# A change to a kernel

A Trainium2 kernel in Tile. Each change is traced through the code before it is run; then its result is given, and at the end why.

## The inputs

From the reference program:

~~~python
D_MODEL = 1024
BATCH = 1
SEQ = 512
DEPTH = 1
DEC_BATCH = 1
DEC_SEQ = 32
PAST_LEN = 1024
CHUNK = 64
Q_BLOCK = 128
DIFF_HEADS = 4
HEAD_DIM = 64
DIFF_WIDTH = DIFF_HEADS * 2 * HEAD_DIM
GMLP_GROUPS = 4
GMLP_CHUNK = 128
GMLP_GROUP_DIM = 128
GMLP_WIDTH = GMLP_GROUPS * GMLP_GROUP_DIM
MIX_WIDTH = DIFF_WIDTH + GMLP_WIDTH
IN_COLS = 3 * DIFF_WIDTH + 2 * GMLP_WIDTH
D_FF = 2816
N_MEM = 256
MEM_HEADS = 4
MEM_HEAD_DIM = D_MODEL // MEM_HEADS
LN_EPS = 1e-5
ALPHA = (2 * DEPTH) ** 0.25
BETA = (8 * DEPTH) ** -0.25
kernel_name = "hybrid_diffattn_gmlp_macaron_deepnorm_stream_step"
F32 = jnp.float32
_first_inputs = setup_inputs
_narrow_inputs = setup_inputs
~~~

The reference program's inputs, by name, type and shape:

~~~text
x_prompt: float32 [1, 512, 1024]
x_sample: float32 [1, 32, 1024]
cache_k: float32 [1, 1, 1024, 4, 2, 64]
cache_v: float32 [1, 1, 1024, 4, 128]
cache_mem_k: float32 [1, 1, 256, 4, 256]
cache_mem_v: float32 [1, 1, 256, 4, 256]
mem_prompt: float32 [1, 256, 1024]
ffn1_w_gu: float32 [1, 1024, 5632]
ffn1_w_down: float32 [1, 2816, 1024]
ln1_g: float32 [1, 1024]
ln1_b: float32 [1, 1024]
w_in: float32 [1, 1024, 2560]
lambda_q1: float32 [1, 64]
lambda_k1: float32 [1, 64]
lambda_q2: float32 [1, 64]
lambda_k2: float32 [1, 64]
subln_g: float32 [1, 128]
gmlp_ln_g: float32 [1, 512]
gmlp_ln_b: float32 [1, 512]
gmlp_ws: float32 [1, 4, 128, 128]
gmlp_bs: float32 [1, 4, 128]
w_out: float32 [1, 1024, 1024]
ln2_g: float32 [1, 1024]
ln2_b: float32 [1, 1024]
cross_wq: float32 [1, 1024, 1024]
cross_wk: float32 [1, 1024, 1024]
cross_wv: float32 [1, 1024, 1024]
cross_wo: float32 [1, 1024, 1024]
ln3_g: float32 [1, 1024]
ln3_b: float32 [1, 1024]
ffn2_w_gu: float32 [1, 1024, 5632]
ffn2_w_down: float32 [1, 2816, 1024]
ln4_g: float32 [1, 1024]
ln4_b: float32 [1, 1024]
~~~

## The kernel

This version passes the check below. Parts that the changes do not touch are left out, as marked.

~~~python
import math
from contextlib import ExitStack
import concourse.bass as bass
import concourse.tile as tile
from concourse import mybir
from concourse.masks import make_identity
from concourse._compat import with_exitstack
F32 = mybir.dt.float32
F32R = mybir.dt.float32r
I32 = mybir.dt.int32
AF = mybir.ActivationFunctionType
ALU = mybir.AluOpType
AX = mybir.AxisListType
P = 128
D_MODEL = 1024
NK = 8
NP_TOK = 512
NS_TOK = 32
T = NP_TOK + NS_TOK
HALF = 272
HALVES = ((0, HALF), (HALF, T))
TOK_TILES = ((0, 128), (128, 128), (256, 128), (384, 128), (512, 32))
PIECES = ((0, 6), (6, 14), (14, 22))
HEADS = 4
HD = 64
PAST = 1024
NMEM = 256
ALPHA = 2.0 ** 0.25
LAM_INIT = 0.2
EPS = 1e-5
SLOPES = [2.0 ** (-2 * (h + 1)) for h in range(HEADS)]
CH = 1024
def stream_order():
    order = []
    def ffn(tag):
        for lo, hi in PIECES:
            for m in range(lo, hi):
                order.append((tag + "g", m))
                order.append((tag + "u", m))
# ... lines 40 to 49 stand in the diff
    order.extend(("wv", i) for i in range(8))
    order.extend(("wk", m) for m in range(NK))
    order.extend(("wq", m) for m in range(NK))
    order.extend(("cmk", i) for i in range(2))
    order.extend(("cmv", i) for i in range(2))
    order.extend(("wo", m) for m in range(NK))
    ffn("ffn2")
    return order
def stream_size(e):
    return (e[2] - e[1]) * P if e[0].endswith("d") else CH
@with_exitstack
def layer_kernel(ctx, tc, d):
    nc = tc.nc
    V, S, G, PE, DMA = nc.vector, nc.scalar, nc.gpsimd, nc.tensor, nc.sync
    cnt = [0]
    def nm(s):
        cnt[0] += 1
        return f"{s}_{cnt[0]}"
    gp = ctx.enter_context(tc.tile_pool(name="gp", bufs=1))
    wp = ctx.enter_context(tc.tile_pool(name="wp", bufs=1))
    acc_pool = ctx.enter_context(tc.tile_pool(name="accp", bufs=2, space=bass.MemoryType.PSUM))
    aux_pool = ctx.enter_context(tc.tile_pool(name="auxp", bufs=4, space=bass.MemoryType.PSUM))
    def acc():
        return acc_pool.tile([P, 2, 512], F32, tag="acc", name=nm("acc"))
    def aux():
        return aux_pool.tile([P, 512], F32, tag="aux", name=nm("aux"))
    def t1(dt=F32):
        return gp.tile([P, HALF], dt, tag="t1", name=nm("t1"), bufs=10)
    def tiny(w=8, dt=F32):
        return gp.tile([P, w], dt, tag="tiny", name=nm("tiny"), bufs=24)
    order = stream_order()
# ... lines 81 to 97 left out
    def emit_split(upto):
        while state["split"] < min(upto, len(order)):
# ... lines 100 to 105 left out
            else:
                hi = wp.tile([P, CH], F32R, tag="whi", name=nm("whi"), bufs=4)
                lo = wp.tile([P, CH], F32R, tag="wlo", name=nm("wlo"), bufs=4)
# ... lines 109 to 114 left out
    def chunks(key, n=1, ahead=1):
        i = state["next"]
        assert order[i][0] == key, (order[i], key)
        state["next"] = i + n
        emit_raw(i + n + 2)
        emit_split(i + n + ahead)
        return [split.pop(j) for j in range(i, i + n)]
    def mm3(ps, cols, wh, wl, xh, xl, first, last):
        for p_, (a, b) in zip(ps, cols):
            PE.matmul(p_, lhsT=wh, rhs=xh[:, a:b], start=first, stop=False)
        for p_, (a, b) in zip(ps, cols):
            PE.matmul(p_, lhsT=wh, rhs=xl[:, a:b], start=False, stop=False)
        for p_, (a, b) in zip(ps, cols):
            PE.matmul(p_, lhsT=wl, rhs=xh[:, a:b], start=False, stop=last)
    def proj(ps, cols, ch, xh, xl, nk):
        wh, wl = ch
        for k in range(nk):
            ks = slice(k * P, (k + 1) * P)
            mm3(ps, cols, wh[:, ks], wl[:, ks], xh[k], xl[k], k == 0, k == nk - 1)
    def const(shape, dt=F32, name=None):
        return gp.tile(shape, dt, name=nm(name or "const"))
    lnp = const([P, 64], name="lnp")
    XH = [gp.tile([P, T], F32R, name=nm("xh")) for _ in range(NK)]
    XL = [gp.tile([P, T], F32R, name=nm("xl")) for _ in range(NK)]
    D = [gp.tile([P, T], F32, name=nm("res")) for _ in range(NK)]
    emit_raw(1)
    for k in range(NK):
        DMA.dma_start(out=D[k], in_=d["xT"][k])
        if k == 0:
            emit_raw(2)
    DMA.dma_start(out=lnp, in_=d["lnp"])
    for k in range(NK):
        S.activation(XH[k], D[k], AF.Copy)
# ... lines 148 to 155 stand in the diff
    G.memset(ones128, 1.0 / 128.0)
    c1024 = const([P, 1], name="c1024")
    G.memset(c1024, 1.0 / 1024.0)
    def rsqrt_cols(v, n, w=P):
        nv, y, t = tiny(), tiny(8, I32), tiny()
        V.tensor_scalar(out=nv[:w, :n], in0=v[:w, :n], scalar1=-0.5, scalar2=None, op0=ALU.mult)
        V.tensor_scalar(
            out=y[:w, :n], in0=v[:w, :n].bitcast(I32), scalar1=-0.5, scalar2=1597463007.0,
            op0=ALU.mult, op1=ALU.add,
        )
        yf = y[:w, :n].bitcast(F32)
        for _ in range(3):
            V.tensor_tensor(out=t[:w, :n], in0=yf, in1=nv[:w, :n], op=ALU.mult)
            V.tensor_tensor(out=t[:w, :n], in0=t[:w, :n], in1=yf, op=ALU.mult)
            y2 = tiny()
            V.scalar_tensor_tensor(
                out=y2[:w, :n], in0=t[:w, :n], scalar=1.5, in1=yf, op0=ALU.add, op1=ALU.mult
            )
            yf = y2[:w, :n]
        return yf
    class PostNorm:
# ... lines 177 to 183 stand in the diff
            dm = D[m][:, a:b]
            V.scalar_tensor_tensor(out=dm, in0=dm, scalar=self.alpha, in1=ps, op0=ALU.mult, op1=ALU.add)
            if m == 0:
                sp = aux()
                PE.matmul(sp[:, :n], lhsT=ones128, rhs=dm, start=True, stop=True)
                self.shift[hf] = sp
            V.tensor_tensor(out=dm, in0=dm, in1=self.shift[hf][:, :n], op=ALU.subtract)
            sq = t1()
# ... lines 192 to 224 stand in the diff
                out=v[:, :nt], in0=q, scalar=EPS, in1=mm[:, :nt], op0=ALU.add, op1=ALU.subtract
            )
            r = rsqrt_cols(v, nt)
            nb = tiny()
            V.scalar_tensor_tensor(
                out=nb[:, :nt], in0=mu, scalar=-1.0, in1=r, op0=ALU.mult, op1=ALU.mult
            )
            out = []
            for col in (r, nb):
                dg = t1()
# ... lines 235 to 241 stand in the diff
                PE.matmul(bp[:, :n], lhsT=ones, rhs=dg, start=True, stop=True)
                out.append(bp)
            R = out[0]
            B = t1()
            S.activation(B, out[1][:, :n], AF.Copy)
            for m in range(NK):
                dm = D[m][:, a:b]
                gi = self.idx * 16 + m
                gc, bc = lnp[:, gi : gi + 1], lnp[:, gi + 8 : gi + 9]
                V.tensor_tensor(out=dm, in0=dm, in1=R[:, :n], op=ALU.mult)
# ... lines 252 to 276 left out
    def both(ch, xh, xl, nk):
        ps = acc()
        proj([ps[:, 0, :HALF], ps[:, 1, :HALF]], HALVES, ch, xh, xl, nk)
        return ps[:, :, :HALF]
    def first_four(keys, xh, xl):
        chs, pss = [], []
        for hf in range(2):
            for j in range(4):
                if hf == 0:
                    chs.append(chunks(keys[j])[0])
                if j % 2 == 0:
                    pss.append(acc())
                proj([pss[-1][:, j % 2, :HALF]], [HALVES[hf]], chs[j], xh, xl, NK)
                yield j, hf, pss[-1][:, j % 2, :HALF]
    def v3(t_):
        return t_.rearrange("p (h n) -> p h n", n=HALF)
    def ffn(tag, ln, split_start):
        with tc.tile_pool(name=nm("ffn"), bufs=1) as fp:
            H_bufs = 16
            def gate_up(hh, hl, pg, pu):
                n = hh.shape[1]
                sg, ht = (fp.tile([P, T], F32, tag="ft", name=nm("ft"), bufs=6) for _ in range(2))
                sv, hv = (t_[:, :n].rearrange("p (h n) -> p h n", n=HALF) for t_ in (sg, ht))
# ... lines 300 to 303 left out
            for pi, (lo, hi) in enumerate(PIECES):
                hhs, hls = [], []
                for m in range(lo, hi):
                    hhs.append(fp.tile([P, T], F32R, tag="H", name=nm("H"), bufs=H_bufs))
                    hls.append(fp.tile([P, T], F32R, tag="H", name=nm("H"), bufs=H_bufs))
# ... lines 309 to 324 left out
                nk = hi - lo
                if pi < len(PIECES) - 1:
                    for m in range(NK):
                        ps = both(chunks(tag + "d")[0], hhs, hls, nk)
                        V.scalar_tensor_tensor(
                            out=v3(D[m]), in0=v3(D[m]), scalar=ALPHA if pi == 0 else 1.0, in1=ps,
                            op0=ALU.mult, op1=ALU.add,
                        )
                else:
                    proj_into_norm(tag + "d", hhs, hls, nk, ln)
# ... lines 335 to 343 stand in the diff
        def neg_abs(dst, w, pats):
            ti = t2(I32)
            for p0, p1, b_ in pats:
                G.iota(ti[p0:p1, :w], pattern=[[-1, w]], base=b_, channel_multiplier=1)
            V.tensor_copy(dst, ti[:, :w])
            V.scalar_tensor_tensor(out=dst, in0=dst, scalar=-1.0, in1=dst, op0=ALU.mult, op1=ALU.min)
        neg_abs(base, 512, [(0, P, 384)])
        G.memset(base[0:64, 448:512], -1e30)
        for c, w in enumerate((512, 512, NS_TOK)):
            neg_abs(base_s[c], w, [(32 * j, 32 * j + 32, PAST - 512 * c) for j in range(4)])
        lam4 = t1()[:, : 4 * HD]
        DMA.dma_start(out=lam4, in_=d["lam"].partition_broadcast(P))
# ... lines 356 to 366 left out
        V.tensor_tensor(out=nlam, in0=le[:, 1:2], in1=le[:, 0:1], op=ALU.subtract)
        V.tensor_scalar(out=nlam, in0=nlam, scalar1=-LAM_INIT, scalar2=None, op0=ALU.add)
        gcol = mp.tile([P, 1], F32, name="gcol")
        DMA.dma_start(out=gcol, in_=d["subln"])
        V.tensor_scalar(out=gcol, in0=gcol, scalar1=1.0 - LAM_INIT, scalar2=None, op0=ALU.mult)
        cvec = mp.tile([P, 1], F32, name="cvec")
        slope_s = []
        G.memset(cvec, 1.0)
        for j in (1, 3):
            G.tensor_copy(cvec[32 * j : 32 * j + 32], nlam[32 * j : 32 * j + 32])
        for pr in range(2):
            s_ = mp.tile([P, 1], F32, name=f"slope_s{pr}")
# ... lines 379 to 385 stand in the diff
        )
        grow = mp.tile([P, 512], F32, name="grow")
        brow = mp.tile([P, 512], F32, name="brow")
        bsr = mp.tile([P, 4, P], F32, name="bsr")
        DMA.dma_start(out=grow, in_=d["glng"].partition_broadcast(P))
        DMA.dma_start(out=brow, in_=d["glnb"].partition_broadcast(P))
        DMA.dma_start(out=bsr, in_=d["gbs"].partition_broadcast(P))
        wst = t2()
        DMA.dma_start(out=wst, in_=d["gws"])
# ... lines 395 to 399 left out
        wsh = mp.tile([P, 4, P], F32R, name="wsh")
        wsl = mp.tile([P, 4, P], F32R, name="wsl")
        wsf = wst.rearrange("p (g t) -> p g t", g=4)
        S.activation(wsh, wsf, AF.Copy)
        V.tensor_tensor(out=wsl, in0=wsf, in1=wsh.bitcast(F32), op=ALU.subtract)
        O = [mp.tile([P, T], F32, name=nm("o")) for _ in range(HEADS)]
        M = mp.tile([P, 4, T], F32, name="M")
        GT = mp.tile([P, 5, 512], F32, name="GT")
# ... lines 408 to 414 stand in the diff
        def q_out(h, qk, ps, cs):
            qs = 0.125 / SLOPES[h]
            qh, ql = qk[0], qk[1]
            S.activation(v3(qh[:, cs]), ps, AF.Copy, scale=qs)
            V.scalar_tensor_tensor(
                out=v3(ql[:, cs]), in0=ps, scalar=qs, in1=v3(qh[:, cs]).bitcast(F32),
                op0=ALU.mult, op1=ALU.subtract,
            )
        def q_done(h, qk):
            hp = h % 2
            for m in range(2):
                rows = slice(64 * m, 64 * m + 64)
                c = 64 * hp + 32 * m
                for src, dst in zip(qk[:2], QS):
                    G.tensor_copy(dst[rows, hp, c : c + 32], src[rows, NP_TOK:T])
        def split_out(f, hi, lo, ps, cs):
            S.activation(v3(f[:, cs]), ps, AF.Copy)
            V.tensor_copy(hi[:, cs], f[:, cs])
            G.tensor_tensor(out=lo[:, cs], in0=f[:, cs], in1=hi[:, cs].bitcast(F32), op=ALU.subtract)
        def k_done(h, qk, kf):
            DMA.dma_start(out=d["kT"][h], in_=kf)
            kn = [mp.tile([P, NS_TOK], F32R, name=nm("kn"), tag="kn", bufs=4) for _ in range(2)]
# ... lines 437 to 473 stand in the diff
                bst = tiny()
                V.bn_stats(out=bst[:w, :6], in_=GT[:w, tt])
                V.bn_aggr(out=mv[:w, 2 * tt : 2 * tt + 2], in_=bst[:w, :6])
            G.memset(v, 1.0)
            mvv = mv[:, :10].rearrange("p (t s) -> p t s", s=2)
            V.tensor_scalar(out=v[:, :4], in0=mvv[:, :4, 1], scalar1=EPS, scalar2=None, op0=ALU.add)
            V.tensor_scalar(out=v[:NS_TOK, 4:5], in0=mv[:NS_TOK, 9:10], scalar1=EPS, scalar2=None, op0=ALU.add)
            r = rsqrt_cols(v, 5)
            for tt, (a, w) in enumerate(TOK_TILES):
                ge = GT[:w, tt]
# ... lines 484 to 491 left out
                vh, vl = t2(F32R), t2(F32R)
                S.activation(vh[:w], ge, AF.Copy)
                V.tensor_tensor(out=vl[:w], in0=ge, in1=vh[:w].bitcast(F32), op=ALU.subtract)
                pm = aux()
                pmv = pm.rearrange("p (g t) -> p g t", g=4)
                for g in range(4):
                    gs = slice(g * P, (g + 1) * P)
                    PE.matmul(pmv[:, g, :w], lhsT=vh[:w, gs], rhs=wsh[:w, g, :w], start=True, stop=False)
                    PE.matmul(pmv[:, g, :w], lhsT=vh[:w, gs], rhs=wsl[:w, g, :w], start=False, stop=False)
                    PE.matmul(pmv[:, g, :w], lhsT=vl[:w, gs], rhs=wsh[:w, g, :w], start=False, stop=True)
                V.tensor_tensor(out=M[:, :, a : a + w], in0=pmv[:, :, :w], in1=bsr[:, :, :w], op=ALU.add)
        ALL = slice(0, T)
        def head_proj(h):
# ... lines 505 to 526 stand in the diff
                    [mp.tile([P, 2, 256], F32R, tag="aT", name=nm("aT"), bufs=6) for _ in range(hf + 1)]
                    for _ in range(2)
                ]
                for i in (2 * hf, 2 * hf + 1):
                    n = P * (i + 1)
                    sc = [aux(), aux()]
                    for m in range(2):
                        rows = slice(64 * m, 64 * m + 64)
                        qc = slice(i * P, i * P + P)
# ... lines 536 to 539 left out
                    nmx, sm, rc = tiny(), tiny(), tiny()
# ... lines 541 to 545 left out
                    for m in range(2):
                        S.activation(
                            e[m][:, :n], e[m][:, :n], AF.Exp, bias=nmx[:, m : m + 1], scale=-1.0,
                            accum_out=sm[:, m : m + 1],
                        )
                    V.reciprocal(out=rc[:, :2], in_=sm[:, :2])
                    V.tensor_tensor(out=rc[:, 2:3], in0=rc[:, 1:2], in1=nlam, op=ALU.mult)
                    V.tensor_scalar(
                        out=e[0][:, :n], in0=e[0][:, :n], scalar1=rc[:, 0:1], scalar2=None, op0=ALU.mult
                    )
                    V.scalar_tensor_tensor(
# ... lines 557 to 587 stand in the diff
        SW = (512, 512, NS_TOK)
        def sample_scores(pr):
            ck = chunks("ck", 2)
            E = [t2(), t2(), t1()]
            mx = tiny()
            for c, n in enumerate(SW):
                sp = aux()
                for hp in range(2):
# ... lines 596 to 609 left out
            nmx, sm, rc = tiny(), tiny(), tiny()
            V.tensor_reduce(out=nmx[:, :1], in_=mx[:, :3], axis=AX.X, op=ALU.min)
            for c, n in enumerate(SW):
                S.activation(
                    E[c][:, :n], E[c][:, :n], AF.Exp, bias=nmx[:, :1], scale=-1.0, accum_out=sm[:, c : c + 1]
                )
            V.tensor_reduce(out=sm[:, 3:4], in_=sm[:, :3], axis=AX.X, op=ALU.add)
            V.reciprocal(out=rc[:, :1], in_=sm[:, 3:4])
# ... lines 618 to 637 stand in the diff
                S.activation(h_, p_[:w, :n], AF.Copy)
                V.tensor_tensor(out=l_, in0=p_[:w, :n], in1=h_.bitcast(F32), op=ALU.subtract)
# ... lines 640 to 675 stand in the diff
                bp = aux()
                PE.matmul(bp[:, : b - a], lhsT=ones, rhs=dg[:, a:b], start=True, stop=True)
                V.scalar_tensor_tensor(
                    out=O[h][:, a:b], in0=O[h][:, a:b], scalar=gcol, in1=bp[:, : b - a],
                    op0=ALU.mult, op1=ALU.mult,
                )
        def u_proj(g):
# ... lines 683 to 715 stand in the diff
        st1 = sample_scores(1)
        gating()
        u_proj(0)
        u_proj(1)
        sample_pv(1, st1)
        for h in range(2, 4):
            sub_norm(h)
        u_proj(2)
        u_proj(3)
        for k in range(NK):
            src = O[k] if k < 4 else M[:, k - 4]
# ... lines 727 to 729 left out
    with tc.tile_pool(name="cross", bufs=1) as cp:
        def t3(dt=F32):
            return cp.tile([P, 512], dt, tag="t3", name=nm("t3"), bufs=8)
        def ptile():
            return cp.tile([P, 512], F32R, tag="pt", name=nm("pt"), bufs=10)
        def qt():
            return cp.tile([P, T], F32R, tag="cq", name=nm("cq"), bufs=16)
        MTH, MTL = [], []
        mk_mem = chunks("mem", 2)
        for i in range(2):
            raw = mk_mem[i][0]
            for j in range(2):
                a, b = qt(), qt()
                src = raw[:, j * 512 : (j + 1) * 512]
# ... lines 744 to 750 left out
        for c in range(2):
            chs = chunks("wv", 4)
            cs = slice(c * 512, (c + 1) * 512)
            for mt in range(2):
                ps = acc()[:, 0]
                for k in range(NK):
                    wh, wl = (t_[:, (k % 2) * 512 : (k % 2) * 512 + 512] for t_ in chs[k // 2])
                    xh, xl = (t_[k][:, mt * P : (mt + 1) * P] for t_ in (MTH, MTL))
# ... lines 759 to 777 left out
        for t_ in QC:
            G.memset(t_.bitcast(F32), 0.0)
        q = {}
        def q_proj(m):
            qh, ql = qt(), qt()
            ps = both(chunks("wq")[0], XH, XL, NK)
            S.activation(v3(qh), ps, AF.Copy, scale=0.0625)
            V.scalar_tensor_tensor(
                out=v3(ql), in0=ps, scalar=0.0625, in1=v3(qh).bitcast(F32), op0=ALU.mult, op1=ALU.subtract
            )
            h = m // 2
# ... lines 789 to 827 stand in the diff
            for b in range(2):
                a = (2 * hf + b) * P
                for dt_ in range(2):
                    kk = 2 * h + dt_
                    for j, (q_, k_) in enumerate(((0, MKH), (0, MKL), (1, MKH))):
                        PE.matmul(
# ... lines 834 to 841 stand in the diff
            for et in range(2):
                c = h * 256 + et * P
                for mt in range(2):
                    for j, (v_, p_) in enumerate(((MVH, pth), (MVH, ptl), (MVL, pth))):
                        PE.matmul(
                            po[:, et * 256 : (et + 1) * 256], lhsT=v_[mt][:, c : c + P],
                            rhs=p_[:, mt * 256 : (mt + 1) * 256],
                            start=mt == 0 and j == 0, stop=mt == 1 and j == 2,
                        )
            for et in range(2):
                kk = 2 * h + et
                src = po[:, et * 256 : (et + 1) * 256]
                cs = slice(256 * hf, 256 * hf + 256)
                S.activation(XH[kk][:, cs], src, AF.Copy)
                V.tensor_tensor(out=XL[kk][:, cs], in0=src, in1=XH[kk][:, cs].bitcast(F32), op=ALU.subtract)
        def sample_cross_scores():
            cmk = chunks("cmk", 2)
            ps = aux()
            for kk in range(NK):
                ms = slice((kk % 4) * NMEM, (kk % 4 + 1) * NMEM)
                for j, (q_, k_) in enumerate(((0, 0), (0, 1), (1, 0))):
                    PE.matmul(
# ... lines 864 to 871 stand in the diff
            po = aux()
            for kk in range(NK):
                h = kk // 2
                for mt in range(2):
                    for j, (v_, p_) in enumerate(((0, pth), (0, ptl), (1, pth))):
                        PE.matmul(
                            po[:, kk * NS_TOK : (kk + 1) * NS_TOK], lhsT=cmv[mt][v_][:, kk * P : (kk + 1) * P],
                            rhs=p_[:, mt * P + h * NS_TOK : mt * P + (h + 1) * NS_TOK],
                            start=mt == 0 and j == 0, stop=mt == 1 and j == 2,
                        )
            for kk in range(NK):
                src = po[:, kk * NS_TOK : (kk + 1) * NS_TOK]
# ... lines 884 to 889 left out
        for hf in range(2):
# ... lines 891 to 893 left out
        for hf in range(2):
# ... lines 895 to 897 left out
        for hf in range(2):
            cross_values(0, hf)
            cross_scores(2, hf)
        for hf in range(2):
# ... lines 902 to 910 left out
def pack(inputs):
    import numpy as np
    def a(name):
        return np.asarray(inputs[name])
    x = np.concatenate([a("x_prompt")[0], a("x_sample")[0]], 0)
    xT = np.ascontiguousarray(x.T).reshape(NK, P, T)
    def mtile(w, c0):
        k = w.shape[0] // P
# ... lines 919 to 924 stand in the diff
    sq = {"wout": a("w_out")[0], "wk": a("cross_wk")[0], "wq": a("cross_wq")[0], "wo": a("cross_wo")[0]}
    wv = a("cross_wv")[0]
    dff = dn["ffn1"].shape[0]
    ckT = a("cache_k")[0, 0].transpose(1, 2, 3, 0).reshape(HEADS, P, PAST)
    cv = a("cache_v")[0, 0]
    cmkT = a("cache_mem_k")[0, 0].reshape(NMEM, D_MODEL).T.reshape(NK, P, NMEM)
    cmv = a("cache_mem_v")[0, 0].reshape(NMEM, D_MODEL)
    memT = a("mem_prompt")[0].T.reshape(NK, P, NMEM)
    def block(e):
        k = e[0]
        if k.startswith("ffn"):
            f, s = k[:4], k[4]
# ... lines 937 to 944 stand in the diff
            return ktile(wv, 512 * (e[1] // 4), e[1] % 4)
# ... lines 946 to 952 stand in the diff
            return cmkT[4 * e[1] : 4 * e[1] + 4].transpose(1, 0, 2).reshape(P, CH)
        if k == "cmv":
            return cmv[e[1] * P : (e[1] + 1) * P]
        raise KeyError(k)
    ws = np.concatenate([np.ascontiguousarray(block(e)).reshape(-1) for e in stream_order()])
    cols = [a(f"ln{i}_{s}")[0].reshape(NK, P).T for i in (1, 2, 3, 4) for s in "gb"]
    return {
        "xT": xT,
        "ws": ws,
        "lnp": np.ascontiguousarray(np.concatenate(cols, 1)),
        "lam": np.concatenate([a(n)[0] for n in ("lambda_q1", "lambda_k1", "lambda_q2", "lambda_k2")]),
        "subln": np.ascontiguousarray(a("subln_g")[0].reshape(P, 1)),
        "glng": np.ascontiguousarray(a("gmlp_ln_g")[0]),
        "glnb": np.ascontiguousarray(a("gmlp_ln_b")[0]),
        "gbs": np.ascontiguousarray(a("gmlp_bs")[0]),
        "gws": np.ascontiguousarray(a("gmlp_ws")[0].transpose(2, 0, 1).reshape(P, 4 * P)),
    }
# ... lines 970 to 976 stand in the diff
}
def kernel(**inputs):
    import numpy as np
    import concourse.bacc as bacc
    from concourse.bass_utils import run_bass_kernel_spmd as run
    nc = bacc.Bacc("TRN2", target_bir_lowering=False, num_devices=1, dynamic_dma_scratch_size=1024)
# ... lines 983 to 985 left out
        d[name] = nc.dram_tensor(f"in_{name}", arr.shape, mybir.dt.from_np(arr.dtype), kind="ExternalInput").ap()
    for name, shape in OUTS.items():
        d[name] = nc.dram_tensor(f"out_{name}", shape, F32, kind="ExternalOutput").ap()
    with tile.TileContext(nc) as tc:
        layer_kernel(tc, d)
    r = run(nc, [arrays], core_ids=[0])
# ... lines 992 to 998 stand in the diff
        y[:n].reshape(1, n, D_MODEL),
        y[n:].reshape(1, NS_TOK, D_MODEL),
        k[:n].reshape(1, 1, n, HEADS, 2, HD),
        v[:n].reshape(1, 1, n, HEADS, 2 * HD),
        mk.reshape(1, 1, NMEM, HEADS, 256),
        got["mv"].reshape(1, 1, NMEM, HEADS, 256),
        k[n:].reshape(1, 1, NS_TOK, HEADS, 2, HD),
        v[n:].reshape(1, 1, NS_TOK, HEADS, 2 * HD),
        got["vn"].reshape(1, 1, NS_TOK, HEADS, P),
    )
~~~

## The check

Each version is built for the chip and then run in the instruction-level simulator with its race detector on. The run must end, and the outputs must be finite and agree with the reference within bounds. A version can fail by a data race, a semaphore race, a deadlock, NaN or inf, wrong values, a read of memory that it has not written, or a refusal by the build. The simulator fills memory that was never written with NaN and refuses most reads of bytes that still belong to an earlier tile. Tile gives a tile its slot at its first write; tiles of one tag take their slots in the order in which the code first writes them, while other ready work may be reordered; a deadlock over slots is found when the kernel is built.

## Change 1, to the kernel above

~~~diff
--- before.py
+++ after.py
@@ -40,10 +40,10 @@
             for m in range(NK):
                 order.append((tag + "d", lo, hi, m))
     ffn("ffn1")
-    order.extend((("q", 0), ("k", 0), ("v", 0), ("q", 1)))
-    order.extend((("k", 1), ("v", 1), ("gv", 0), ("ck", 0), ("ck", 1)))
-    order.extend((("q", 2), ("k", 2), ("v", 2), ("gv", 1), ("cv", 0), ("cv", 1)))
-    order.extend((("q", 3), ("k", 3), ("v", 3), ("gv", 2), ("gv", 3), ("ck", 2), ("ck", 3)))
+    order.extend((("q", 0), ("k", 0), ("v", 0), ("v", 1)))
+    order.extend((("q", 1), ("k", 1), ("gv", 0), ("gv", 1), ("ck", 0), ("ck", 1)))
+    order.extend((("q", 2), ("k", 2), ("v", 2), ("v", 3), ("cv", 0), ("cv", 1)))
+    order.extend((("q", 3), ("k", 3), ("gv", 2), ("gv", 3), ("ck", 2), ("ck", 3)))
     order.extend((("u", 0), ("u", 1), ("cv", 2), ("cv", 3), ("u", 2), ("u", 3)))
     order.extend(("wout", m) for m in range(NK))
     order.extend(("mem", i) for i in range(2))
@@ -148,8 +148,6 @@
         V.tensor_tensor(out=XL[k], in0=D[k], in1=XH[k].bitcast(F32), op=ALU.subtract)
     identF = const([P, P], name="identF")
     make_identity(nc, identF)
-    identR = const([P, P], F32R, name="identR")
-    G.tensor_copy(identR, identF)
     ones = const([P, P], name="ones")
     G.memset(ones, 1.0)
     ones128 = const([P, P], name="ones128")
@@ -177,7 +175,7 @@
         def __init__(self, idx, alpha=1.0, last=False):
             self.idx, self.alpha, self.last = idx, alpha, last
             self.shift, self.s, self.q = {}, {}, {}
-            self.prev, self.tail = {}, {}
+            self.prev = {}
         def add(self, m, hf, ps):
             a, b = HALVES[hf]
             n = b - a
@@ -192,33 +190,33 @@
             S.activation(sq, dm, AF.Square)
             if m == 0:
                 self.prev[hf] = (dm, sq)
-            elif m == NK - 1:
-                self.tail[hf] = (dm, sq)
             else:
                 if m == 1:
                     self.s[hf], self.q[hf] = t1(), t1()
                     s0, q0 = self.prev.pop(hf)
                 else:
                     s0, q0 = self.s[hf], self.q[hf]
-                G.tensor_tensor(out=self.s[hf], in0=s0, in1=dm, op=ALU.add)
+                eng = V if m == NK - 1 else G
+                eng.tensor_tensor(out=self.s[hf], in0=s0, in1=dm, op=ALU.add)
                 G.tensor_tensor(out=self.q[hf], in0=q0, in1=sq, op=ALU.add)
         def finish(self, hf):
             a, b = HALVES[hf]
             n = b - a
-            starts = (0, 128, HALF - 128)
             nt = 3
             widths = (128, 128, HALF - 256)
             st = aux()
-            for o_, parts in ((0, (self.s[hf], self.tail[hf][0])), (nt, (self.q[hf], self.tail[hf][1]))):
-                for j, c in enumerate(starts):
-                    for i, t_ in enumerate(parts):
-                        PE.matmul(
-                            st[:, o_ + j : o_ + j + 1], lhsT=t_[:, c : c + P], rhs=c1024,
-                            start=i == 0, stop=i == 1,
-                        )
+            for i, t_ in enumerate((self.s[hf], self.q[hf])):
+                for j, w in enumerate(widths):
+                    PE.matmul(
+                        st[:w, 2 * j + i : 2 * j + i + 1], lhsT=t_[:, j * P : j * P + w], rhs=c1024,
+                        start=True, stop=True,
+                    )
             mq = tiny()
-            V.tensor_copy(mq[:, : 2 * nt], st[:, : 2 * nt])
-            mu, q = mq[:, :nt], mq[:, nt : 2 * nt]
+            G.memset(mq, 1.0)
+            V.tensor_copy(mq[:, :4], st[:, :4])
+            V.tensor_copy(mq[: widths[2], 4:6], st[: widths[2], 4:6])
+            mqv = mq[:, :6].rearrange("p (t s) -> p t s", s=2)
+            mu, q = mqv[:, :, 0], mqv[:, :, 1]
             mm, v = tiny(), tiny()
             V.tensor_tensor(out=mm[:, :nt], in0=mu, in1=mu, op=ALU.mult)
             V.scalar_tensor_tensor(
@@ -235,7 +233,7 @@
                 for j in range(nt):
                     w = widths[j]
                     V.tensor_scalar(
-                        out=dg[:, j * P : j * P + w], in0=identF[:, P - w :],
+                        out=dg[:, j * P : j * P + w], in0=identF[:, :w],
                         scalar1=col[:, j : j + 1], scalar2=None, op0=ALU.mult,
                     )
                 bp = aux()
@@ -335,9 +333,9 @@
     ffn("ffn1", PostNorm(0), False)
     with tc.tile_pool(name="mid", bufs=1) as mp:
         def t2(dt=F32):
-            return mp.tile([P, 512], dt, tag="t2", name=nm("t2"), bufs=8)
+            return mp.tile([P, 512], dt, tag="t2", name=nm("t2"), bufs=7)
         def tp(dt=F32):
-            return mp.tile([P, T], dt, tag="tp", name=nm("tp"), bufs=4)
+            return mp.tile([P, T], dt, tag="tp", name=nm("tp"), bufs=3)
         base = mp.tile([P, 512], F32, name="base")
         base_s = [mp.tile([P, 512], F32, name="base_s0"), mp.tile([P, 512], F32, name="base_s1"),
                   mp.tile([P, NS_TOK], F32, name="base_s2")]
@@ -379,7 +377,7 @@
             for j in range(2):
                 G.memset(s_[64 * j : 64 * j + 64], -SLOPES[2 * pr + j])
             slope_s.append(s_)
-        comb = mp.tile([P, 64], F32R, name="comb")
+        comb = mp.tile([P, 64], F32, name="comb")
         idv = identF.rearrange("p (h m q) -> p h m q", h=2, m=2)
         V.tensor_tensor(
             out=comb.rearrange("p (h q) -> p h q", h=2), in0=idv[:, :, 0], in1=idv[:, :, 1], op=ALU.add
@@ -408,7 +406,6 @@
         QS = [mp.tile([P, 2, P], F32R, name=nm("qs")) for _ in range(2)]
         for t_ in QS:
             G.memset(t_.bitcast(F32), 0.0)
-        SV = [[mp.tile([NS_TOK, P], F32R, name=nm("sv")) for _ in range(2)] for _ in range(HEADS)]
         KN, VT = {}, {}
         def qk_tiles():
             return [mp.tile([P, T], F32R, tag="qk", name=nm("qk"), bufs=8) for _ in range(4)]
@@ -437,37 +434,37 @@
             for t_, s_ in zip(kn, qk[2:]):
                 G.tensor_copy(t_, s_[:, NP_TOK:T])
             KN[h] = kn
-        def v_done(h, vf, vh, vl):
-            DMA.dma_start(out=d["vT"][h], in_=vf)
-            vt = [mp.tile([P, 4, P], F32R, tag="vt", name=nm("vt"), bufs=4) for _ in range(2)]
-            pn = aux()
-            for i, (src, dst) in enumerate(zip((vh, vl), vt)):
-                pt = aux()
-                for tt in range(4):
-                    ts = slice(tt * P, (tt + 1) * P)
-                    PE.matmul(pt[:, ts], lhsT=src[:, ts], rhs=identR, start=True, stop=True)
-                PE.matmul(pn[:NS_TOK, i * P : (i + 1) * P], lhsT=src[:, NP_TOK:T], rhs=identR, start=True, stop=True)
-                ptv = pt.rearrange("p (t e) -> p t e", t=4)
-                if i == 0:
-                    S.activation(dst, ptv, AF.Copy)
-                    S.activation(SV[h][0], pn[:NS_TOK, :P], AF.Copy)
-                else:
-                    V.tensor_copy(dst, ptv)
-                    V.tensor_copy(SV[h][1], pn[:NS_TOK, P : 2 * P])
-            VT[h] = vt
-        def gv_out(f, hi, lo, ps, cs):
-            S.activation(v3(f[:, cs]), ps, AF.Gelu_apprx_tanh)
-            V.tensor_copy(hi[:, cs], f[:, cs])
-            G.tensor_tensor(out=lo[:, cs], in0=f[:, cs], in1=hi[:, cs].bitcast(F32), op=ALU.subtract)
-        def gv_done(m, hi, lo):
-            pt, pn = aux(), aux()
+        def tok_major(ch, ps, tt):
+            a, w = TOK_TILES[tt]
+            for k in range(NK):
+                wh, wl = (c[:, (k % 4) * 256 : (k % 4) * 256 + 256] for c in ch[k // 4])
+                xh, xl = XH[k][:, a : a + w], XL[k][:, a : a + w]
+                PE.matmul(ps[:w], lhsT=xh, rhs=wh, start=k == 0, stop=False)
+                PE.matmul(ps[:w], lhsT=xh, rhs=wl, start=False, stop=False)
+                PE.matmul(ps[:w], lhsT=xl, rhs=wh, start=False, stop=k == NK - 1)
+        def v_tiles(pr, ch, tts):
+            vt = VT.setdefault(pr, [])
+            for n_, tt in enumerate(tts):
+                a, w = TOK_TILES[tt]
+                if n_ % 2 == 0:
+                    ps2 = acc()
+                ps = ps2[:, n_ % 2, :256]
+                tok_major(ch, ps, tt)
+                vf = t1()[:w, :256]
+                vh, vl = (mp.tile([P, 256], F32R, tag="vt", name=nm("vt"), bufs=14) for _ in range(2))
+                S.activation(vf, ps[:w], AF.Copy)
+                DMA.dma_start(out=d["v"][a : a + w, pr * 256 : (pr + 1) * 256], in_=vf)
+                V.tensor_copy(vh[:w], vf)
+                G.tensor_tensor(out=vl[:w], in0=vf, in1=vh[:w].bitcast(F32), op=ALU.subtract)
+                vt.append((vh, vl))
+        def gv_tiles(c):
+            ch = chunks("gv", 2)
             for tt, (a, w) in enumerate(TOK_TILES):
-                dst = pt[:, a : a + P] if tt < 4 else pn[:NS_TOK, :P]
-                PE.matmul(dst, lhsT=hi[:, a : a + w], rhs=identR, start=True, stop=False)
-                PE.matmul(dst, lhsT=lo[:, a : a + w], rhs=identR, start=False, stop=True)
-            ms = slice(m * P, (m + 1) * P)
-            V.tensor_copy(GT[:, :4, ms], pt.rearrange("p (t e) -> p t e", t=4))
-            V.tensor_copy(GT[:NS_TOK, 4, ms], pn[:NS_TOK, :P])
+                if tt % 2 == 0:
+                    ps2 = acc()
+                ps = ps2[:, tt % 2, :256]
+                tok_major(ch, ps, tt)
+                S.activation(GT[:w, tt, c * 256 : (c + 1) * 256], ps[:w], AF.Gelu_apprx_tanh)
         def gating():
             mv, v = tiny(16), tiny()
             for tt, (a, w) in enumerate(TOK_TILES):
@@ -505,22 +502,14 @@
             qk = qk_tiles()
             q_out(h, qk, both(chunks("q")[0], XH, XL, NK), ALL)
             q_done(h, qk)
-            kv_proj(h, qk)
-            return qk
-        def kv_proj(h, qk):
             kf = tp()
             split_out(kf, qk[2], qk[3], both(chunks("k")[0], XH, XL, NK), ALL)
             k_done(h, qk, kf)
-            vf, vh, vl = tp(), tp(F32R), tp(F32R)
-            split_out(vf, vh, vl, both(chunks("v")[0], XH, XL, NK), ALL)
-            v_done(h, vf, vh, vl)
-        def gv_proj(m):
-            f, hi, lo = tp(), tp(F32R), tp(F32R)
-            gv_out(f, hi, lo, both(chunks("gv")[0], XH, XL, NK), ALL)
-            gv_done(m, hi, lo)
+            return qk
         def attention(h, qh, ql, kh, kl):
             sl = SLOPES[h]
-            vt = VT[h]
+            vt = VT[h // 2]
+            hs = slice((h % 2) * P, (h % 2 + 1) * P)
             for hf in range(2):
                 nkt = 2 * hf + 2
                 aT = [
@@ -557,31 +546,23 @@
                         out=e[0][:, :n], in0=e[1][:, :n], scalar=rc[:, 2:3], in1=e[0][:, :n],
                         op0=ALU.mult, op1=ALU.add,
                     )
-                    ah, al = t2(F32R), t2(F32R)
-                    S.activation(ah[:, :n], e[0][:, :n], AF.Copy)
-                    V.tensor_tensor(
-                        out=al[:, :n], in0=e[0][:, :n], in1=ah[:, :n].bitcast(F32), op=ALU.subtract
-                    )
                     qo = (i % 2) * P
-                    for src, dst, eng in ((ah, aT[0], S), (al, aT[1], V)):
-                        pt = aux()
-                        for kt in range(i + 1):
-                            ks = slice(kt * P, (kt + 1) * P)
-                            PE.matmul(pt[:, ks], lhsT=src[:, ks], rhs=identR, start=True, stop=True)
-                        for u, dt_ in enumerate(dst):
-                            w = min(2, i + 1 - 2 * u)
-                            o_ = dt_[:, :w, qo : qo + P]
-                            i_ = pt[:, u * 256 : u * 256 + w * P].rearrange("p (k q) -> p k q", q=P)
-                            if eng is S:
-                                S.activation(o_, i_, AF.Copy)
-                            else:
-                                V.tensor_copy(o_, i_)
+                    pt = aux()
+                    for kt in range(i + 1):
+                        ks = slice(kt * P, (kt + 1) * P)
+                        PE.matmul(pt[:, ks], lhsT=e[0][:, ks], rhs=identF, start=True, stop=True)
+                    for u in range(hf + 1):
+                        w = min(2, i + 1 - 2 * u)
+                        th, tl = (aT[j][u][:, :w, qo : qo + P] for j in range(2))
+                        p_ = pt[:, u * 256 : u * 256 + w * P].rearrange("p (k q) -> p k q", q=P)
+                        S.activation(th, p_, AF.Copy)
+                        V.tensor_tensor(out=tl, in0=p_, in1=th.bitcast(F32), op=ALU.subtract)
                 po = aux()
                 for kt in range(nkt):
                     c0 = P if kt == nkt - 1 else 0
                     for j, (v_, a_) in enumerate(((0, 0), (0, 1), (1, 0))):
                         PE.matmul(
-                            po[:, c0:256], lhsT=vt[v_][:, kt], rhs=aT[a_][kt // 2][:, kt % 2, c0:256],
+                            po[:, c0:256], lhsT=vt[kt][v_][:, hs], rhs=aT[a_][kt // 2][:, kt % 2, c0:256],
                             start=kt == 0 and j == 0, stop=kt == nkt - 1 and j == 2,
                         )
                 V.tensor_copy(O[h][:, 256 * hf : 256 * hf + 256], po[:, :256])
@@ -618,20 +599,14 @@
             V.tensor_tensor(out=rc[:, 1:2], in0=rc[:, :1], in1=cvec, op=ALU.mult)
             pt, pn = aux(), aux()
             for c, n in enumerate(SW):
-                eh, el = (t2(F32R), t2(F32R)) if c < 2 else (t1(F32R), t1(F32R))
-                S.activation(eh[:, :n], E[c][:, :n], AF.Copy, scale=rc[:, 1:2])
-                V.scalar_tensor_tensor(
-                    out=el[:, :n], in0=E[c][:, :n], scalar=rc[:, 1:2], in1=eh[:, :n].bitcast(F32),
-                    op0=ALU.mult, op1=ALU.subtract,
+                V.tensor_scalar(
+                    out=E[c][:, :n], in0=E[c][:, :n], scalar1=rc[:, 1:2], scalar2=None, op0=ALU.mult
                 )
-                for kt in range(max(1, n // P)):
-                    w = min(n, P)
+                w = min(n, P)
+                for kt in range(n // w):
                     k0 = (4 * c + kt) * 64
                     dst = pt[:, k0 : k0 + 64] if c < 2 else pn[:NS_TOK, :64]
-                    for j, e_ in enumerate((eh, el)):
-                        PE.matmul(
-                            dst, lhsT=e_[:, kt * P : kt * P + w], rhs=comb, start=j == 0, stop=j == 1
-                        )
+                    PE.matmul(dst, lhsT=E[c][:, kt * P : kt * P + w], rhs=comb, start=True, stop=True)
             tT = [(t2(F32R), t1(F32R)) for _ in range(2)]
             for i_, p_, n, w in ((0, pt, 512, P), (1, pn, 64, NS_TOK)):
                 h_, l_ = tT[0][i_][:w, :n], tT[1][i_][:w, :n]
@@ -640,36 +615,42 @@
             return tT
         def sample_pv(pr, tT):
             cv = chunks("cv", 2)
-            po = aux()
+            po = aux()[:64, :256]
+            for kt in range(9):
+                for j, (v_, a_) in enumerate(((0, 0), (0, 1), (1, 0))):
+                    if kt < 8:
+                        lt = tT[a_][0][:, kt * 64 : (kt + 1) * 64]
+                        rt = cv[kt // 4][v_][:, (kt % 4) * 256 : (kt % 4 + 1) * 256]
+                    else:
+                        lt = tT[a_][1][:NS_TOK, :64]
+                        rt = VT[pr][4][v_][:NS_TOK]
+                    PE.matmul(po, lhsT=lt, rhs=rt, start=kt == 0 and j == 0, stop=kt == 8 and j == 2)
+            ob = t1()
+            S.activation(ob[:64, :256], po, AF.Copy)
+            pq = aux()
             for hp in range(2):
-                h = 2 * pr + hp
-                dst = po[:, hp * NS_TOK : (hp + 1) * NS_TOK]
-                for kt in range(9):
-                    for j, (v_, a_) in enumerate(((0, 0), (0, 1), (1, 0))):
-                        c = hp * NS_TOK
-                        if kt < 8:
-                            lt = cv[hp][v_][:, kt * P : (kt + 1) * P]
-                            rt = tT[a_][0][:, kt * 64 + c : kt * 64 + c + NS_TOK]
-                        else:
-                            lt = SV[h][v_]
-                            rt = tT[a_][1][:NS_TOK, c : c + NS_TOK]
-                        PE.matmul(dst, lhsT=lt, rhs=rt, start=kt == 0 and j == 0, stop=kt == 8 and j == 2)
+                r_ = slice(hp * NS_TOK, (hp + 1) * NS_TOK)
+                PE.matmul(
+                    pq[:, r_], lhsT=ob[:64, hp * P : (hp + 1) * P], rhs=identF[:64, r_], start=True, stop=True
+                )
             for hp in range(2):
-                V.tensor_copy(O[2 * pr + hp][:, NP_TOK:T], po[:, hp * NS_TOK : (hp + 1) * NS_TOK])
+                V.tensor_copy(O[2 * pr + hp][:, NP_TOK:T], pq[:, hp * NS_TOK : (hp + 1) * NS_TOK])
         def sub_norm(h):
             sq = tp()
             S.activation(sq, O[h], AF.Square)
             st = aux()
-            for j, c in enumerate((0, 128, 256, 384, 416)):
-                PE.matmul(st[:, j : j + 1], lhsT=sq[:, c : c + P], rhs=ones128[:, :1], start=True, stop=True)
+            for j, (c, w) in enumerate(TOK_TILES):
+                PE.matmul(st[:w, j : j + 1], lhsT=sq[:, c : c + w], rhs=ones128[:, :1], start=True, stop=True)
             v = tiny()
-            V.tensor_scalar(out=v[:, :5], in0=st[:, :5], scalar1=EPS, scalar2=None, op0=ALU.add)
+            G.memset(v, 1.0)
+            V.tensor_scalar(out=v[:, :4], in0=st[:, :4], scalar1=EPS, scalar2=None, op0=ALU.add)
+            V.tensor_scalar(out=v[:NS_TOK, 4:5], in0=st[:NS_TOK, 4:5], scalar1=EPS, scalar2=None, op0=ALU.add)
             r = rsqrt_cols(v, 5)
             dg = tp()
             for j in range(5):
                 w = P if j < 4 else NS_TOK
                 V.tensor_scalar(
-                    out=dg[:, j * P : j * P + w], in0=identF[:, P - w :], scalar1=r[:, j : j + 1],
+                    out=dg[:, j * P : j * P + w], in0=identF[:, :w], scalar1=r[:, j : j + 1],
                     scalar2=None, op0=ALU.mult,
                 )
             for a, b in HALVES:
@@ -683,33 +664,33 @@
             u = tp()
             S.activation(v3(u), both(chunks("u")[0], XH, XL, NK), AF.Gelu_apprx_tanh)
             G.tensor_tensor(out=M[:, g], in0=M[:, g], in1=u, op=ALU.mult)
-        QK = {0: qk_tiles(), 1: qk_tiles()}
-        kf, vf, vh, vl = tp(), tp(), tp(F32R), tp(F32R)
-        for j, hf, ps in first_four(["q", "k", "v", "q"], XH, XL):
-            ps = ps.rearrange("p (h n) -> p h n", h=1)
+        QK = {0: qk_tiles()}
+        kf = tp()
+        cq, ck_ = chunks("q")[0], chunks("k")[0]
+        cv_ = None
+        for hf in range(2):
             cs = slice(*HALVES[hf])
-            if j % 3 == 0:
-                q_out(j // 3, QK[j // 3], ps, cs)
-            elif j == 1:
-                split_out(kf, QK[0][2], QK[0][3], ps, cs)
-            else:
-                split_out(vf, vh, vl, ps, cs)
+            ps = acc()
+            for j, ch in enumerate((cq, ck_)):
+                proj([ps[:, j, :HALF]], [HALVES[hf]], ch, XH, XL, NK)
+            q_out(0, QK[0], ps[:, 0:1, :HALF], cs)
+            split_out(kf, QK[0][2], QK[0][3], ps[:, 1:2, :HALF], cs)
+            if hf == 0:
+                cv_ = chunks("v", 2)
+            v_tiles(0, cv_, (0, 1) if hf == 0 else (2, 3, 4))
         q_done(0, QK[0])
         k_done(0, QK[0], kf)
-        v_done(0, vf, vh, vl)
-        q_done(1, QK[1])
         attention(0, *QK[0])
-        kv_proj(1, QK[1])
-        gv_proj(0)
+        QK[1] = head_proj(1)
+        gv_tiles(0)
         attention(1, *QK[1])
         st0 = sample_scores(0)
         QK[2] = head_proj(2)
-        gv_proj(1)
+        v_tiles(1, chunks("v", 2), range(5))
+        sample_pv(0, st0)
         attention(2, *QK[2])
-        sample_pv(0, st0)
         QK[3] = head_proj(3)
-        gv_proj(2)
-        gv_proj(3)
+        gv_tiles(1)
         for h in range(2):
             sub_norm(h)
         attention(3, *QK[3])
@@ -789,39 +770,30 @@
             for src, dst in zip((qh, ql), QC):
                 G.tensor_copy(dst[:, m, 32 * h : 32 * h + 32], src[:, NP_TOK:T])
             q[m] = (qh, ql)
-        def softmax_split(ps, n_maps):
-            pv = ps[:, : n_maps * NMEM].rearrange("p (b m) -> p b m", m=NMEM)
+        def softmax_T(ps, n_maps):
+            n = n_maps * NMEM
+            pv = ps[:, :n].rearrange("p (b m) -> p b m", m=NMEM)
             mx, sm, rc = tiny(), tiny(), tiny()
             V.tensor_reduce(out=mx[:, :n_maps], in_=pv, axis=AX.X, op=ALU.max, negate=True)
-            e, ph, pl = t3(), t3(F32R), t3(F32R)
+            e = t3()
             for b in range(n_maps):
                 bs = slice(b * NMEM, (b + 1) * NMEM)
                 S.activation(
                     e[:, bs], ps[:, bs], AF.Exp, bias=mx[:, b : b + 1], scale=1.0, accum_out=sm[:, b : b + 1]
                 )
             V.reciprocal(out=rc[:, :n_maps], in_=sm[:, :n_maps])
+            pt = aux()
             for b in range(n_maps):
                 bs = slice(b * NMEM, (b + 1) * NMEM)
-                S.activation(ph[:, bs], e[:, bs], AF.Copy, scale=rc[:, b : b + 1])
-                V.scalar_tensor_tensor(
-                    out=pl[:, bs], in0=e[:, bs], scalar=rc[:, b : b + 1], in1=ph[:, bs].bitcast(F32),
-                    op0=ALU.mult, op1=ALU.subtract,
-                )
-            return ph, pl
-        def transposed(src, n_maps, eng):
-            pt = aux()
-            for b in range(n_maps):
+                V.tensor_scalar(out=e[:, bs], in0=e[:, bs], scalar1=rc[:, b : b + 1], scalar2=None, op0=ALU.mult)
                 for mt in range(2):
                     o_ = (mt * n_maps + b) * P
                     s_ = (b * 2 + mt) * P
-                    PE.matmul(pt[:, o_ : o_ + P], lhsT=src[:, s_ : s_ + P], rhs=identR, start=True, stop=True)
-            dst = ptile()
-            n = 2 * n_maps * P
-            if eng is S:
-                S.activation(dst[:, :n], pt[:, :n], AF.Copy)
-            else:
-                V.tensor_copy(dst[:, :n], pt[:, :n])
-            return dst
+                    PE.matmul(pt[:, o_ : o_ + P], lhsT=e[:, s_ : s_ + P], rhs=identF, start=True, stop=True)
+            th, tl = ptile(), ptile()
+            S.activation(th[:, :n], pt[:, :n], AF.Copy)
+            V.tensor_tensor(out=tl[:, :n], in0=pt[:, :n], in1=th[:, :n].bitcast(F32), op=ALU.subtract)
+            return th, tl
         PT = {}
         def cross_scores(h, hf):
             ps = aux()
@@ -834,8 +806,7 @@
                             ps[:, b * NMEM : (b + 1) * NMEM], lhsT=q[kk][q_][:, a : a + P], rhs=k_[:, kk],
                             start=dt_ == 0 and j == 0, stop=dt_ == 1 and j == 2,
                         )
-            ph, pl = softmax_split(ps, 2)
-            PT[h, hf] = transposed(ph, 2, S), transposed(pl, 2, V)
+            PT[h, hf] = softmax_T(ps, 2)
         def cross_values(h, hf):
             pth, ptl = PT.pop((h, hf))
             po = aux()
@@ -864,8 +835,7 @@
                         ps[:, :NMEM], lhsT=QC[q_][:, kk], rhs=cmk[kk // 4][k_][:, ms],
                         start=kk == 0 and j == 0, stop=kk == NK - 1 and j == 2,
                     )
-            ph, pl = softmax_split(ps, 1)
-            PT["s"] = transposed(ph, 1, S), transposed(pl, 1, V)
+            PT["s"] = softmax_T(ps, 1)
         def sample_cross_values():
             pth, ptl = PT.pop("s")
             cmv = chunks("cmv", 2)
@@ -919,6 +889,8 @@
         return w[:, c0 : c0 + P].reshape(k, P, P).transpose(1, 0, 2).reshape(P, k * P)
     def ktile(w, c0, i):
         return w[2 * i * P : 2 * (i + 1) * P, c0 : c0 + 512].reshape(2, P, 512).transpose(1, 0, 2).reshape(P, CH)
+    def rows4(w, i):
+        return w[4 * i * P : 4 * (i + 1) * P].reshape(4, P, 256).transpose(1, 0, 2).reshape(P, CH)
     w_in = a("w_in")[0]
     gu = {"ffn1": a("ffn1_w_gu")[0], "ffn2": a("ffn2_w_gu")[0]}
     dn = {"ffn1": a("ffn1_w_down")[0], "ffn2": a("ffn2_w_down")[0]}
@@ -937,8 +909,11 @@
             if s == "d":
                 return mtile(dn[f][e[1] * P : e[2] * P], e[3] * P)
             return mtile(gu[f], e[1] * P + (dff if s == "u" else 0))
-        if k in ("q", "k", "v", "u", "gv"):
-            return mtile(w_in, {"q": 0, "k": 512, "v": 1024, "u": 1536, "gv": 2048}[k] + e[1] * P)
+        if k in ("q", "k", "u"):
+            return mtile(w_in, {"q": 0, "k": 512, "u": 1536}[k] + e[1] * P)
+        if k in ("v", "gv"):
+            c0 = (1024 if k == "v" else 2048) + 256 * (e[1] // 2)
+            return rows4(w_in[:, c0 : c0 + 256], e[1] % 2)
         if k in sq:
             return mtile(sq[k], e[1] * P)
         if k == "wv":
@@ -946,7 +921,7 @@
         if k == "ck":
             return ckT[e[1]]
         if k == "cv":
-            return cv[:, e[1]].reshape(8, P, P).transpose(1, 0, 2).reshape(P, CH)
+            return rows4(cv[:, 2 * (e[1] // 2) : 2 * (e[1] // 2) + 2].reshape(PAST, 256), e[1] % 2)
         if k == "mem":
             return memT[4 * e[1] : 4 * e[1] + 4].transpose(1, 0, 2).reshape(P, CH)
         if k == "cmk":
@@ -970,7 +945,7 @@
 OUTS = {
     "yT": (NK, P, T),
     "kT": (HEADS, P, T),
-    "vT": (HEADS, P, T),
+    "v": (T, 512),
     "vn": (NS_TOK, 512),
     "mkT": (NK, P, NMEM),
     "mv": (NMEM, D_MODEL),
@@ -992,7 +967,7 @@
     got = {name: np.asarray(r.results[0][f"out_{name}"]) for name in OUTS}
     y = np.ascontiguousarray(got["yT"].reshape(D_MODEL, T).T)
     k = np.ascontiguousarray(got["kT"].reshape(512, T).T)
-    v = np.ascontiguousarray(got["vT"].reshape(512, T).T)
+    v = got["v"]
     mk = np.ascontiguousarray(got["mkT"].reshape(D_MODEL, NMEM).T)
     n = NP_TOK
     return (
~~~

### Trace

1. Hunks in order.
- Stream order: 4 "v" and 4 "gv" chunks, regrouped in pairs.
- `identR` and `SV` go; `comb` becomes F32.
- `PostNorm`: no `tail`; statistics over widths 128, 128, 16; `mq` memset; `identF[:, :w]`.
- `t2` bufs 8→7, `tp` 4→3.
- `tok_major`, `v_tiles` (tag "vt", [128,256] F32R, 14 bufs) and `gv_tiles` replace the transposing versions.
- `attention`, `sample_scores`, `softmax_T`: scale in place, transpose by F32 matmul into `aux`, split afterwards.
- `sample_pv`: `po` is [64,256], then transposed through `pq`.
- `sub_norm`: `TOK_TILES` widths.
- Main sequence rewritten; `sample_pv(0)` moves ahead of `attention(2)`.
- `pack` gains `rows4`; output "v" is (544,512).

2. Do `chunks` keys match the stream? The calls run q, k, v×2 | q, k, gv×2, ck×2 | q, k, v×2, cv×2 | q, k, gv×2, ck×2 | u, u, cv×2, u, u. This equals the four `order.extend` lines plus the unchanged fifth, so the assert holds, taking `sample_pv` lines as printed.

3. Do four "whi"/"wlo" slots hold the prologue? Number the chunks q0=0, k0=1, v0=2, v1=3, q1=4, k1=5.
- `chunks("q")` splits up to index 1 (upto 2). `chunks("k")` has upto 1+1+1=3 and splits v0.
- In hf=0, `chunks("v", 2)` has i=2, n=2, ahead=1: `emit_split(5)` splits v1 and q1.
- Five chunks are then emitted: q0, k0, v0, v1, q1. With `bufs=4`, q1's write needs the slot of q0, released after `proj(..., cq)` for hf=1.

The old prologue had the same shape: at the fourth `chunks` call in `first_four`, upto is 3+1+1=5, with all four chunks read again in hf=1. A fifth split waiting for a slot is thus not by itself a cycle, since other ready work may be reordered. The test is whether the hf=1 `proj` of `cq` depends on anything behind q1's split. It needs an `acc` slot (step 4) and XH/XL second halves, neither tied to "whi". The bodies of `emit_raw` and `emit_split` are left out.

4. `acc` slots (2) in the prologue. A = `ps` of hf 0, freed by `q_out` and `split_out`. B = `ps2` for tiles 0,1, needing v0 and v1, which hold slots 3 and 4. C = `ps` of hf 1 takes A's slot. Then D (tiles 2,3) and E (tile 4) follow as B and C are freed. C's matmuls free q0 and k0, and q1's split proceeds. No cycle forms.

5. Weight slots later. At `v_tiles(1, chunks("v", 2))` the live set is v2, v3 and cv0 ahead, with k2 already consumed. `sample_pv(0)` holds cv0, cv1, with q3 ahead. At these two calls it is at most three plus a draining one; four suffice.

6. "vt" slots: 14. Pair 0 takes 10 tiles. Tiles tt 0..3 (8 slots) are last read in `attention(1)`; tt 4 (2 slots) in `sample_pv(0)`. Pair 1 writes 10 after `attention(1)`: 2 still held + 10 = 12 ≤ 14. A slot is taken from the free pool, so the fifteenth tile uses one released by `attention(1)`. Bytes: 14 × 1 KiB = 14 KiB against 4 × 2 KiB + 8 × 512 B of `SV` = 12 KiB. `t2` gives back 2048 B, `tp` 2176 B, `identR` 512 B. The net is a decrease of about 2.6 KiB.

7. `t2` at 7. `st0` holds two `t2` tiles (`tT[0][0]`, `tT[1][0]`) only across `head_proj(2)` and `v_tiles`, which use none. `sample_scores` needs E0, E1 plus those two: 4. `st1` is held over `gating`, which needs vh, vl: 4, and its release by `sample_pv(1)` stands behind `u_proj(0)` and `u_proj(1)` in code order. `u_proj` multiplies into M, written by `gating`, which has 5 free slots. `wst` is released once `wsh`/`wsl` are made. The allocation of `e` in `attention` is left out; the removed `ah`, `al` lower demand by two per trip.

8. `tp` at 3. `head_proj` uses one (`kf`), `sub_norm` two (`sq` dies before `dg` is written), `u_proj` one. Each tile is freed by readers that precede later writers in code order.

9. `t1` (10) and `tiny` (24). `vf` is short-lived. `PostNorm` holds s, q per half plus `dg`, `B`; the two tail tiles are gone. `G.memset(mq, 1.0)` is a first write of a "tiny" tile that is ready early, but same-tag first writes keep code order, so it cannot seize slots ahead of earlier tiles.

10. Unwritten reads in `finish`. Matmul outputs: `st[:128, 0..3]`, `st[:16, 4:6]`; column 2j+i. The copies read exactly those. Rows 16..127 of `mq[:, 4:6]` hold 1.0: v = 1+EPS−1 ≈ 1e-5 > 0, finite rsqrt. `identF[:, :16]` is zero on those rows, so `dg` gets finite × 0. Token 256+r sits on row r, column r: correct. With m=7 added into s and q, all eight k-tiles count. Each `start=True, stop=True` matmul stands alone; the Trainium skill, PSUM — Partial Sum Buffer, states that a first matmul clears the written-bits, not the data, so earlier columns survive. `sub_norm` follows the same pattern with 32 rows and `v` preset to 1.0.

11. `tok_major`. `rows4(w, i)` places row (4i+j)·128+p at [p, j·256:], and `ch[k // 4]`, `(k % 4) * 256` picks k-tile k. Output [w,256] = xᵀW, both operands F32R. The two halves of `ps2` are separate banks of 512 floats. For tt=4, only `[:32]` is written and read: `vf`, `vh[:w]`, and `VT[pr][4][v_][:NS_TOK]`. GpSimd touches only SBUF (`vf`, `vh`, `vl`). The five DMAs per pair cover rows 0..543; two pairs cover 512 columns. `GT[:w, tt]` is filled by `gv_tiles(0)` and `(1)` before `gating`.

12. `attention`. i=0: w=1, writes aT[u=0][:, :1, 0:128]. i=1: w=2, cols 128:256. i=2: u=0 w=2, u=1 w=1. i=3: both w=2. The last kt reads from c0=128, skipping the unwritten quarter. `vt[kt][v_][:, hs]` is [128 tokens,128 dims] of head h, kt ≤ 3. ScalarE then VectorE read `pt`; `tl` depends on `th`, and Tile serialises a same-bank pair of two engines within one tile. One PSUM input per VectorE op.

13. `sample_pv`. `po` rows are hp·32+q, columns two heads × 128; `cv[kt // 4]` holds key tile kt for heads 2pr, 2pr+1. One group of 27 matmuls on 64 partitions. `pq[:, r_]` = `ob[:64, hp·128:]`ᵀ · `identF[:64, r_]` picks rows of head hp with columns of head hp. Both operands start at partition 0, F32. `E[c]` and `comb` are both F32; c=2 gives w=32, one trip.

14. `softmax_T`. n = 512 or 256; `o_` covers (mt·n_maps+b)·128, all written before the copy. `ps` and `pt` take 2 of 4 `aux` slots. Scaling is in place over identical ranges.

15. Weighing. Keys, layouts, slot counts and written ranges close on printed lines. The riskiest point is the fifth weight split in the prologue, closed because the hf=1 `proj` over `cq` needs a free `acc` slot and the XH/XL second halves. The riskiest new access is `mq[:, 4:6]`, closed by `G.memset(mq, 1.0)`. A residual chance of a slot deadlock lies in the smaller pools. The forecast is a pass.

Verdict before the run: it passes the check (chance of passing: 77 in 100).

### Result

The version passed the check.

## Why change 1 passed

A near version failed with a data race:

~~~text
PsumBankConflict: PSUM bank conflict (core 0): PE WRITE(aux_676_5600) and the earlier PE WRITE(aux_676_5600) both use PSUM bank 7, partitions 0-31, and nothing orders them: the earlier instruction is PE instruction #3997 and engine PE is only synchronized with PE instructions through #3992. PSUM collision: two Tensor Engine matmuls from different row tiles (stationary operands at SBUF partitions 0 and 32, tiling mode 32x128) write the same PSUM bank quadrant (partitions 0-127 and 0-127) without ordering. The PE array runs different row tiles of one tiling mode concurrently; on trn2 this is NRT error 1004 (PSUM_COLLISION) at 4 or more fp32 columns per matmul and silently wrong sums at 1-2 col [cut]
~~~

From that version to this one:

~~~diff
--- before.py
+++ after.py
@@ -632,5 +632,5 @@
                 r_ = slice(hp * NS_TOK, (hp + 1) * NS_TOK)
                 PE.matmul(
-                    pq[:, r_], lhsT=ob[r_, hp * P : (hp + 1) * P], rhs=identF[r_, r_], start=True, stop=True
+                    pq[:, r_], lhsT=ob[:64, hp * P : (hp + 1) * P], rhs=identF[:64, r_], start=True, stop=True
                 )
             for hp in range(2):
~~~

The near version broke at the transpose at the end of `sample_pv`, where two matmuls, one per `hp`, write columns 0:32 and 32:64 of the single `aux` tile `pq`, one PSUM bank, 128 partitions each.

The near version used `lhsT=ob[r_, ...]` with `rhs=identF[r_, r_]`. Its stationary operands start at partition 0 for hp=0 and 32 for hp=1, 32 rows each: the message's "SBUF partitions 0 and 32, tiling mode 32x128". The message names only `aux_676_5600`; `pq` is likely that tile, since this line is the only difference between the versions.

The rule comes from the message and from the Trainium skill, PSUM — Partial Sum Buffer, which agree: different row tiles of one tiling mode may not write one PSUM bank quadrant at once, and software must order them; the collision raises error 1004 at 4 or more fp32 columns. Each matmul here writes 32 columns.

The passing line, `lhsT=ob[:64, hp * P : (hp + 1) * P], rhs=identF[:64, r_]`, contracts over 64 partitions from partition 0 for both heads, so both matmuls use the same row tile and queue order suffices. Head selection moves into the columns `r_` of the identity; the other head's 32 rows meet zeros, and `S.activation(ob[:64, :256], po, AF.Copy)` has written all 64 rows. Behaviour on the chip: not run.

The trace in hindsight. The deciding fact stands in step 13, "Both operands start at partition 0", but the trace never asked whether the two `pq` matmuls share a bank from different row tiles, and step 15 ranked `mq[:, 4:6]` and the fifth weight split as riskier.

Step 9 is loose, not wrong, in "the two tail tiles are gone": `tail` held `dm`, a slice of `D[m]`, and `sq`, so one `t1` tile per half, two in all, and these are no longer held until `finish`. The `sq` of m=7 is still allocated, only released sooner.

Steps 3 and 5 rested on the body of `emit_raw`, left out, and on that of `emit_split`, which is printed only in part (step 3 calls it left out), step 7 on the left-out allocation of `e`. The pass settles the slot-deadlock doubt for "whi"/"wlo", `t2` at 7, `tp` at 3 and "vt" at 14.

To carry over. When a change adds several matmuls writing one PSUM tile, check the start partition of each `lhsT`: slices of 32 rows starting at different 32-row offsets are different row tiles and, unordered, can collide in one bank. A shared start at partition 0 with selection through identity columns avoids this, provided every contracted row is written.
